# A change to a kernel

A Trainium2 kernel in raw Bass. Each change is traced through the code before it is run; then its result is given, and at the end why.

## The inputs

From the reference program:

~~~python
D_MODEL = 1024
BATCH = 1
SEQ = 256
DEPTH = 2
N_MIXERS = 2
N_CONV_LAYERS = (DEPTH + 1) // 2
N_ATTN_LAYERS = DEPTH // 2
N_HEADS = 16
HEAD_DIM = D_MODEL // N_HEADS
MOBA_BLOCK = 256
MOBA_TOP_K = 3
Q_CHUNK = 64
CONV_WIDTH = 31
D_FF = 4 * D_MODEL
N_MOD = 6
EPS = 1e-6
GRID_W = 64
CTX_LEN = 256
CHUNK = 128
A_WIDTH = 2 * D_MODEL
A_GROUPS = 8
A_GW = A_WIDTH // A_GROUPS
HEAD_DIM_2 = 64
N_HEADS_2 = D_MODEL // HEAD_DIM_2
N_KV_HEADS = N_HEADS_2 // 4
GQA_GROUP = N_HEADS_2 // N_KV_HEADS
B_WIDTH = N_HEADS_2 * HEAD_DIM_2
KV_WIDTH = N_KV_HEADS * HEAD_DIM_2
WINDOW = 128
ATT_BLOCK = 128
BAND = ATT_BLOCK + 2 * WINDOW
ROPE_AXIS_DIM = HEAD_DIM_2 // 2
ROPE_BASE = 10000.0
LN_EPS = 1e-5
NEG_INF = -1e30
_drawn_inputs = setup_inputs
def setup_inputs(seed=0):
    out = dict(first_inputs(seed))
    for name, value in second_inputs(seed + 1).items():
        if name != "x":
            out[name + "_2"] = value
    return out
def setup_inputs(seed=0):
    import zlib
    import numpy as np
    out = dict(_drawn_inputs(seed))
    spreads = {}
    factors = {'conv_b_in': 8.0,
     'conv_dw_b': 7.645,
     'conv_ln_b': 8.0,
     'conv_b_out': 8.0,
     'attn_q_norm_g': 8.0,
     'attn_k_norm_g': 6.382,
     'ctx_2': 8.0,
     'c_ctx_2': 4.108,
     'ada_b_2': 8.0,
     'ln_b_2': 4.027,
     'a_ln_g_2': 8.0,
     'a_ln_b_2': 8.0,
     'a_b_s_2': 8.0,
     'b_w_in_2': 2.703,
     'b_sink_2': 64.0,
     'b_w_out_2': 2.768}
    for name, (base, spread) in spreads.items():
        noise = np.random.default_rng([zlib.crc32(name.encode()), seed]).standard_normal(out[name].shape)
        drawn = base * np.exp(spread * noise) if base else spread * noise
        out[name] = __import__('jax').numpy.asarray(drawn.astype(out[name].dtype))
    for name, factor in factors.items():
        out[name] = (out[name] * factor).astype(out[name].dtype)
    return out
~~~

## The kernel

This version passes the check below. Parts that the changes do not touch are left out, as marked.

~~~python
import math
from contextlib import ExitStack
import numpy as np
import concourse.bass as bass
from concourse import mybir
P = 128
D = 1024
KT = D // P
T = 256
UC = 256
UNIT = KT * UC
RING = 4
SPLITS = 2
PAIRS = 3
HEADS = 16
DH = D // HEADS
# ... lines 17 to 24 left out
EPS = 1e-6
# ... lines 26 to 36 left out
UNITS = []
for j in range(4):
    UNITS += [("conv_a", j), ("conv_g", j)]
CONV_OUT = len(UNITS)
UNITS += [("conv_out", j) for j in range(4)]
MLP0 = len(UNITS)
UNITS += mlp_units(0)
QKV = len(UNITS)
# ... lines 45 to 47 left out
MLP1 = len(UNITS)
# ... lines 49 to 57 left out
MIX_B = len(UNITS)
# ... lines 59 to 62 left out
NW = len(UNITS)
VECTORS = [(block, layer, part) for block, parts in ((1, 6), (2, 3)) for layer in range(2)
           for part in range(parts)]
VEC = {v: i for i, v in enumerate(VECTORS)}
MOD_BEFORE = [0] * NW
# ... lines 68 to 74 stand in the diff
    46, 47, 48, 49, 50, 51, 52, 53,
    55, 56, 62, 64,
    66, 68, 71, 73, 76, 78, 81, 83,
    94, 95, 96, 97,
# ... lines 79 to 136 left out
XU_A = XU_MLP1 + 32
XU_B = XU_A + 32
SET = [KT * i for i in range(12)]
FIRST_OF_SET = {0: 0, CONV_OUT: 1, MLP0: 2, QKV: 3, WO: 4, MLP1: 5, MIX_A: 7, MIX_B: 8, B_OUT: 10}
# ... lines 141 to 155 stand in the diff
for _name, _k in (
    ("ada_b", 96), ("ada_b_2", 48), ("mix_g", 16), ("mlp_g", 16),
    ("conv_b_in", 16), ("conv_dw", STEPS * SHIFTS * KT), ("conv_dw_b", 8), ("conv_ln_g", 8), ("conv_ln_b", 8),
    ("conv_b_out", 8), ("qn_g", 1), ("kn_g", 1), ("ln_g_2", 16), ("ln_b_2", 16), ("a_ln_g", 16),
# ... lines 160 to 174 left out
    return sum(1 for u in UNITS[:w] if u[0] == "w1")
def head_of(k, off):
    return 4 * (2 * (k // 4) + off) + k % 4
def build(nc, stream, cols_in, cond_in, const_in, x_in, ctx_in, ws_in, bs_in, out):
    with ExitStack() as ctx:
        def sb(name, shape, dt=F32):
            return ctx.enter_context(nc.sbuf_tensor(name, shape, dt))
        def sem(name):
            return ctx.enter_context(nc.semaphore(name))
# ... lines 184 to 190 left out
        V = sb("V", [P, 8192])
        HT = sb("HT", [P, KT * T])
# ... lines 193 to 204 left out
        neg_sink = sb("neg_sink", [P, HEADS])
        gain3 = sb("gain3", [P, 2, KT])
        shift3 = sb("shift3", [P, 2, KT])
        mod1 = sb("mod1", [P, 12, KT])
        mod2 = sb("mod2", [P, 6, 2, KT])
        gate_b = sb("gate_b", [P, KT])
        rows = sb("rows", [P, 3, T])
        bst = sb("bst", [P, 4, 4, 6])
# ... lines 213 to 218 stand in the diff
        XH, XL = X_both[:, 0], X_both[:, 1]
        FH, FL = F_both[:, 0], F_both[:, 1]
        def stat_rows(n):
# ... lines 222 to 227 stand in the diff
        slopes = con[0:HEADS, CONST["slopes"]:CONST["slopes"] + 1]
        block_mask = con[:, CONST["block"]:CONST["block"] + CHANS]
        perm = con[:, CONST["perm"]:CONST["perm"] + P]
        alibi = SM[:, 1, 0:3 * P]
# ... lines 232 to 234 left out
        rq = rows[0:HEADS, 0, :]
# ... lines 236 to 238 left out
        def cl(name, i=0, n=1):
            return col[:, COLS[name] + i:COLS[name] + i + n]
        U = V[:, 0:KT * (T + PAD)].rearrange("p (k t) -> p k t", k=KT)
        CV = V[:, 2304:2304 + 2048].rearrange("p (k t) -> p k t", k=KT)
        TS = V[:, 4352:4352 + 2048].rearrange("p (k t) -> p k t", k=KT)
# ... lines 244 to 253 left out
        ROPED = [(Q[:, 2 * j:2 * j + 2, :], Q_hi[:, 2 * j:2 * j + 2, :], Q_lo[:, 2 * j:2 * j + 2, :])
# ... lines 255 to 258 left out
        H = HT[:, :].rearrange("p (k t) -> p k t", k=KT)
# ... lines 260 to 295 left out
        dot_done = sem("dot_done")
        mod_step = sem("mod_step")
        sq_ready = sem("sq_ready")
# ... lines 299 to 304 stand in the diff
        h_scaled = sem("h_scaled")
        h_final = sem("h_final")
        acts_hi = sem("acts_hi")
        acts_lo = sem("acts_lo")
        x_updated = sem("x_updated")
        drained = {"act": sem("drained_act"), "dve": sem("drained_dve"), "x": x_updated,
                   "value": sem("drained_values"),
                   "sum": sem("blocks_summed")}
# ... lines 313 to 315 left out
        diag_ready = sem("diag_ready")
        u_shifted = [sem(f"u_shifted{b}") for b in range(2)]
        conv_summed = sem("conv_summed")
# ... lines 319 to 325 stand in the diff
        f_sq = sem("f_sq")
        f_lo = sem("f_lo")
        q_sum = sem("q_sum")
# ... lines 329 to 374 left out
        roped_hi = sem("roped_hi")
        roped_lo = sem("roped_lo")
        block = ctx.enter_context(nc.Block())
# ... lines 378 to 384 stand in the diff
                c = UNIT * AHEAD[w]
                return [m[:, c:c + UNIT].rearrange("p (k c) -> p k c", k=KT) for m in (FH, FL)]
            return w_hi[:, w % SPLITS], w_lo[:, w % SPLITS]
# ... lines 388 to 395 left out
        def tiles(w, n):
            return pair(w).rearrange("p (i t) -> p i t", i=2)[:, :, 0:n]
        A_OUT_2 = UNITS.index(("a_out", 1, 0))
        @block.sync
        def _(sp):
# ... lines 401 to 403 left out
            for n in range(NS):
# ... lines 405 to 407 left out
                if n in SHIFT_AT:
                    j = SHIFT_AT.index(n)
                    sp.wait_ge(drained["dve"], DRAINED[2 * j + 1][1])
                    if j >= 2:
                        sp.wait_ge(conv_summed, j - 1)
# ... lines 413 to 440 left out
            for k in range(0, KT, 2):
                sp.wait_ge(h_final, k + 2)
                sp.dma_start(out[:, k:k + 2, :], H[:, k:k + 2, :]).then_inc(out_stored, 16)
            sp.wait_ge(out_stored, 16 * (KT // 2))
        @block.scalar
        def _(act):
            A = nc.scalar.activation
            def split_hi(w):
                n = WHERE[w]
                act.wait_ge(slot_loaded[n % RING], 16 * (n // RING + 1))
                if w >= SPLITS:
                    act.wait_ge(unit_done, w - 4 if w in AHEAD else w - SPLITS + 1)
                A(halves(w)[0].rearrange("p k c -> p (k c)"), raw[:, n % RING, :],
                  ACT.Copy).then_inc(weight_hi, 1)
            def squares(n, src, dst, ready, tiles_=range(KT)):
                for k in tiles_:
                    ready(k)
                    A(dst[:, k, :], src[:, k, :], ACT.Square).then_inc(sq_ready, 1)
            def rstd(n):
# ... lines 460 to 469 stand in the diff
                    act.wait_ge(h_scaled, first + k + 1)
                    A(XH[:, k, c:c + T], src[:, k, :], ACT.Identity, bias=bias(k))\
                        .then_inc(acts_hi, 1)
            def modulated_hi(m, src, c, which):
                for k in which:
                    A(XH[:, k, c:c + T], src[:, k, :], ACT.Identity, bias=mod2[:, 0, m, k:k + 1],
                      scale=mod2[:, 1, m, k:k + 1]).then_inc(acts_hi, 1)
            def shift_copies(j):
                act.wait_ge(drained["dve"], DRAINED[2 * j + 1][1])
                if j >= 2:
                    act.wait_ge(conv_summed, j - 1)
# ... lines 481 to 485 left out
            def conv_copy(j):
                act.wait_ge(conv_summed, j + 1)
                for i in range(2):
                    A(CV[:, 2 * j + i, :], conv_bank(j)[:, i, :], ACT.Identity,
                      bias=cl("conv_dw_b", 2 * j + i)).then_inc(conv_copied, 1)
            def copy_block(w):
# ... lines 492 to 499 left out
                elif UNITS[w - 2][0] == "w2" and u[0] in ("w1", "w2"):
                    act.wait_ge(x_updated, X_DONE[w - 2])
                A(dst, tiles(w, 2 * T)[:, :, T:2 * T], ACT.Copy).then_inc(block_copied, 1)
# ... lines 503 to 512 left out
            def drain(w):
# ... lines 514 to 519 left out
                elif w in JOINED:
                    act.wait_ge(drained["sum"], DRAINED[w][1])
                elif w in LAST:
                    act.wait_ge(half_done, LAST.index(w) + 1)
# ... lines 524 to 526 left out
                if kind == "conv_g":
                    j = u[1]
                    for i in range(2):
                        if j >= 1:
                            act.wait_ge(drained["dve"], DRAINED[w - 2][1])
                        A(EV[:, j % 2, i * T:(i + 1) * T], tiles(w, T)[:, i, :], ACT.Sigmoid,
                          bias=cl("conv_b_in", 8 + 2 * j + i)).then_inc(gate_sigmoid, 1)
                elif kind == "conv_out":
# ... lines 535 to 538 left out
                    for i in range(2):
# ... lines 540 to 544 left out
                        ins = A(e[:, i * T:(i + 1) * T], tiles(w, T)[:, i, :], ACT.Identity,
                                bias=gate_b[:, k:k + 1], scale=mod1[:, 2, k:k + 1])
# ... lines 547 to 612 left out
                if kind in ("k", "v"):
                    if w == QKV + 4:
                        act.wait_ge(q_prep, 2)
                        A(rq, rq, ACT.Sqrt).then_inc(q_rstd, 1)
                    if kind == "v" and u[1] == 0:
                        act.wait_ge(k_prep, 2)
                        A(rk, rk, ACT.Sqrt).then_inc(k_rstd, 1)
                    if kind == "v" and u[1] == 2:
                        nc.scalar.preload_act_table(ACT.Exp)
            def attention_1(a, b):
                for p in range(a, b):
                    if 5 <= p < KT + 5:
                        k = p - 5
                        act.wait_ge(alibi_out, k + 1)
                        A(XH[:, k, 0:T], misc[:, k % 2, 0:T], ACT.Copy).then_inc(acts_hi, 1)
                    if p < KT:
                        b = p % 3
                        for off in range(2):
                            for t, (a, c) in enumerate(((0, P), (P, 3 * P))):
                                i = 2 * off + t
                                act.wait_ge(alibi_max, 4 * p + i + 1)
                                A(S1[off][:, b, a:c], S1[off][:, b, a:c], ACT.Exp,
                                  bias=sm[:, b, i:i + 1], scale=-1.0,
                                  accum_out=sm[:, b, 4 + i:5 + i]).then_inc(alibi_exp, 1)
                    if 2 <= p < KT + 2:
                        h = p - 2
                        act.wait_ge(alibi_turned, 2 * h + 1)
                        A(PT1[0][:, h % 2, :], prod[:, 1, 0:3 * P], ACT.Copy).then_inc(alibi_copied_act, 1)
                    if p == KT + 2:
                        split_hi(WO + 1)
            def roped_tiles_hi(a, b):
                for n in range(a, b):
                    src, hi, _ = ROPED[n]
                    act.wait_ge(roped, 3 * (n + 1))
                    A(hi, src, ACT.Copy).then_inc(roped_hi, 1)
            def attention_2(a, b):
                for p in range(a, b):
                    if p == 2:
                        roped_tiles_hi(4, 5)
                    if p >= 6 and p % 2 == 0:
                        k = (p - 6) // 2
                        act.wait_ge(o_gated, k + 1)
                        A(XH[:, k, 0:T], H[:, k, :], ACT.Copy).then_inc(acts_hi, 1)
# ... lines 656 to 670 left out
            def boundary(n):
                if n in (MLP0, QKV, MLP1):
                    i, s, shift = {MLP0: (2, 2, 3), QKV: (3, 3, 6), MLP1: (4, 5, 9)}[n]
                    rstd(i)
                    act.wait_ge(unit_done, n)
                    biased_hi(i, s, lambda k: mod1[:, shift, k:k + 1])
# ... lines 677 to 694 stand in the diff
                    act.wait_ge(row_sums, 1)
                    act.wait_ge(f_lo, 32)
                    A(RSB, misc[:, :, :].rearrange("p a (b c) -> p (a b) c", c=P), ACT.Copy)\
                        .then_inc(row_copied, 1)
                    act.wait_ge(acts_lo, SET[8])
                    A(X[:, :, :], X[:, :, :], ACT.Copy, scale=ALPHA).then_inc(x_scaled, 1)
                elif n == MIX_B:
                    squares(5, X, H, lambda k: act.wait_ge(centred, 8 + k + 1))
# ... lines 703 to 707 left out
            A(cond_t[:, 0, :], cond[:, 0, :], ACT.Sigmoid).then_inc(cond_sigmoid, 1)
            act.wait_ge(params_loaded, 32)
            A(beta_x[:, :], cl("ln_b_2", 0, 8), ACT.Copy, scale=ALPHA).then_inc(beta_ready, 1)
# ... lines 711 to 714 left out
            for s in range(NW + 2):
# ... lines 716 to 743 left out
                if s == COND_2_UNIT - 3:
                    act.wait_ge(cond_loaded, 32)
                    A(cond_t, cond_2, ACT.Sigmoid).then_inc(cond_sigmoid, 1)
                if s == MIX_B + 2:
                    squares(6, C, H2, lambda k: act.wait_ge(centred, 16 + k + 1))
# ... lines 749 to 803 left out
        def _(dve):
            vec = nc.vector
            stt, ts, tt = vec.scalar_tensor_tensor, vec.tensor_scalar, vec.tensor_tensor
            count = {"x": 0, "mod": 0, "dots": 0}
            def split_lo(w):
                n = WHERE[w]
                hi, lo = halves(w)
                dve.wait_ge(weight_hi, w if w in AHEAD else w + 2 if w + 1 in AHEAD else w + 1)
                ins = tt(lo.rearrange("p k c -> p (k c)"), raw[:, n % RING, :],
                         hi.rearrange("p k c -> p (k c)").bitcast(F32), ALU.subtract)
                if w in AHEAD:
                    assert WHERE[w] == WHERE[w - 1] + 1
                    ins.then_inc(ahead_split, 1)
                    dve.wait_ge(ahead_split, sorted(AHEAD).index(w) + 1)
                else:
                    ins.then_inc(unit_consumed, 2 if w + 1 in AHEAD else 1)
# ... lines 820 to 823 left out
            def dots(n, pieces=(0, 1)):
# ... lines 825 to 827 left out
                got = dot[:, vi % 2]
                if quarter == 0 and vi >= 2 and 0 in pieces:
                    dve.wait_ge(mod_step, MOD_DONE[vi - 2])
                for i in pieces:
                    k = 2 * quarter + i
                    w = raw[:, n % RING, i * D:(i + 1) * D]
                    if block_no == 2:
                        vec.tensor_tensor_reduce(scrap, w, cond[:, 0, :], 1.0, 0.0, ALU.mult, ALU.add,
                                                 got[:, 0, k:k + 1]).then_inc(dot_done, 1)
# ... lines 837 to 852 left out
            def finish_vector(vi):
                block_no, layer, part = VECTORS[vi]
                dve.wait_ge(unit_consumed, LAST_CHUNK[vi] + 1)
                if block_no == 1:
                    got = dot[:, vi % 2, 0, :]
                    m = mod1[:, 6 * layer + part, :]
                    b = cl("ada_b", 8 * (6 * layer + part), 8)
                    if part in (1, 4):
                        step(stt(out=m, in0=got, scalar=1.0, in1=b, op0=ALU.add, op1=ALU.add))
                        dve.wait_ge(mod_step, count["mod"])
# ... lines 863 to 865 left out
                    if layer == 0 and part == 2:
                        dve.wait_ge(mod_step, count["mod"])
                        step(tt(gate_b[:, :], m, cl("conv_b_out", 0, 8), ALU.mult))
                else:
                    for i in range(2):
                        got = dot[:, vi % 2, i, :]
# ... lines 872 to 874 left out
                    if (layer, part) == (1, 1):
                        dve.wait_ge(mod_step, count["mod"])
# ... lines 877 to 880 left out
                        dve.wait_ge(mod_step, count["mod"])
# ... lines 882 to 884 left out
            def update_x(ins_of):
                if count["x"] >= 1:
                    dve.wait_ge(x_updated, max(1, count["x"] - 7))
                ins_of().then_inc(x_updated, 1)
                count["x"] += 1
            def centre(n, src):
                m = LN_INDEX[n]
                mu, _, _, bank = stat_rows(n)
                dve.wait_ge(stat_done, MEAN_DONE[n])
                ts(mu, bank[:, T:2 * T], 1.0 / D, None, ALU.mult).then_inc(mean_ready, 1)
# ... lines 895 to 900 stand in the diff
                if n in BY_TOKEN:
                    var, bank = token_rs[:, :], misc[:, :, 0]
# ... lines 903 to 909 stand in the diff
                    dve.wait_ge(conv_summed, 1)
                taps = cl("conv_dw", DIAGS * j, DIAGS)
# ... lines 912 to 923 stand in the diff
                    if k >= a + 1:
                        dve.wait_ge(acts_hi, SET[s] + k)
                        stt(out=XL[:, k - 1, c:c + T], in0=dst[:, k - 1, :], scalar=bias(k - 1),
                            in1=XH[:, k - 1, c:c + T].bitcast(F32), op0=ALU.add, op1=ALU.subtract)\
                            .then_inc(acts_lo, 1)
            def modulate_and_split(s, m, src, c, first, a):
                for k in range(a, a + 3):
                    if k < a + 2:
                        ts(H[:, k, :], src[:, k, :], mod2[:, 1, m, k:k + 1],
                           mod2[:, 0, m, k:k + 1], ALU.mult, ALU.add).then_inc(h_scaled, 1)
                    if k >= a + 1:
                        dve.wait_ge(h_scaled, first + k)
                        dve.wait_ge(acts_hi, SET[s] + k)
                        tt(XL[:, k - 1, c:c + T], H[:, k - 1, :], XH[:, k - 1, c:c + T].bitcast(F32),
                           ALU.subtract).then_inc(acts_lo, 1)
            def join(w):
# ... lines 940 to 945 left out
                tt(dst, tiles(w, T), dst, ALU.add).then_inc(drained["sum"], 1)
            def drain(w):
# ... lines 948 to 970 left out
                elif kind == "w1":
# ... lines 972 to 975 left out
                    tt(fl, ei, fh.bitcast(F32), ALU.subtract).then_inc(f_lo, 1)
                elif kind in ("w2", "wo", "b_out"):
# ... lines 978 to 980 left out
                    for i in range(2):
                        k = 2 * j + i
                        if w in JOINED:
                            dve.wait_ge(drained["sum"], DRAINED[w][1])
                        elif w in LAST and i == 0:
                            dve.wait_ge(half_done, LAST.index(w) + 1)
# ... lines 987 to 1055 left out
            def roped_tiles_lo(a, b):
                for n in range(a, b):
                    src, hi, lo = ROPED[n]
# ... lines 1059 to 1133 left out
            def attention_1(a, b):
                dve.wait_ge(params_loaded, 112)
                for p in range(a, b):
                    if p >= 5 and p < KT + 5:
                        k = p - 5
                        dve.wait_ge(acts_hi, SET[4] + k + 1)
                        tt(XL[:, k, 0:T], misc[:, k % 2, 0:T], XH[:, k, 0:T].bitcast(F32),
                           ALU.subtract).then_inc(acts_lo, 1)
# ... lines 1142 to 1154 left out
                    if 1 <= p <= KT:
                        e = (p - 1) % 3
                        dve.wait_ge(alibi_exp, 4 * p)
                        vec.reciprocal(sm[:, e, 8:12], sm[:, e, 4:8]).then_inc(alibi_inverse, 1)
                        dve.wait_ge(alibi_inverse, p)
                        for t, (a, c) in enumerate(((0, P), (P, 3 * P))):
                            m = S1[0][:, e, a:c]
                            ts(m, m, sm[:, e, 8 + t:9 + t], None, ALU.mult).then_inc(alibi_scaled_dve, 1)
# ... lines 1163 to 1167 left out
            def attention_2(a, b):
                dve.wait_ge(sink_negated, 1)
                for p in range(a, b):
# ... lines 1171 to 1181 left out
                    if 1 <= p <= HEADS:
                        e = (p - 1) % 3
                        dve.wait_ge(pair_exp, 2 * p)
                        vec.reciprocal(sm[:, e, 4:6], sm[:, e, 2:4]).then_inc(pair_inverse, 1)
                        dve.wait_ge(pair_inverse, p)
                        m = S2[0][:, e, 0:512]
                        ts(m, m, sm[:, e, 4:5], None, ALU.mult).then_inc(scaled_dve, 1)
                    if p == 2:
                        roped_tiles_lo(4, 5)
                    if p >= 5 and p % 2 == 1:
                        k = (p - 5) // 2
                        dve.wait_ge(pair_out, 2 * (k + 1))
                        tt(H[:, k, :], misc[:, k % 2, 0:T], SZ[:, k, :], ALU.mult).then_inc(o_gated, 1)
                    if p >= 6 and p % 2 == 0:
                        k = (p - 6) // 2
                        dve.wait_ge(acts_hi, SET[10] + k + 1)
                        tt(XL[:, k, 0:T], H[:, k, :], XH[:, k, 0:T].bitcast(F32), ALU.subtract)\
                            .then_inc(acts_lo, 1)
            def boundary(n):
                if n in (0, MLP0, QKV, MLP1):
                    i, s, scale, shift = {0: (0, 0, 1, 0), MLP0: (2, 2, 4, 3), QKV: (3, 3, 7, 6),
                                          MLP1: (4, 5, 10, 9)}[n]
                    if n:
                        variance(i, EPS)
# ... lines 1206 to 1224 stand in the diff
                elif n == WO:
                    attention_1(2, KT + 6)
                elif n == MIX_B:
                    centre(5, X)
                    variance(5, LN_EPS)
                    scale_and_split(5, 8, X, H, lambda k: gain3[:, 0, k:k + 1],
# ... lines 1231 to 1233 left out
            vec.memset(U[:, :, 0:PAD], 0.0).then_inc(padded, 1)
# ... lines 1235 to 1237 left out
            tt(gqk[:, :], cl("qn_g"), cl("kn_g"), ALU.mult).then_inc(gqk_ready, 1)
            dve.wait_ge(gqk_ready, 1)
            at = 0
            for s in range(NW + 2):
# ... lines 1242 to 1248 left out
                if s < NW:
                    while at < WHERE[s]:
                        dots(at)
                        at += 1
                        if at == 5:
# ... lines 1254 to 1260 stand in the diff
                    dve.wait_ge(mod_step, count["mod"])
                    boundary(0)
                if s - 2 in JOINED:
                    join(s - 2)
# ... lines 1265 to 1285 left out
                if s in (MIX_B + 6, MIX_B + 7):
                    for k in range(4 * (s - (MIX_B + 6)), 4 * (s - (MIX_B + 5))):
                        stt(out=X[:, k, :], in0=X[:, k, :], scalar=cl("ln_g_2", k),
                            in1=stat_rows(5)[2], op0=ALU.mult, op1=ALU.mult).then_inc(x_restored, 1)
                if s > 1 and s - 1 in FIRST_OF_SET:
                    dve.wait_ge(mod_step, max(1, count["mod"]))
# ... lines 1292 to 1299 left out
                if 0 <= s - (CTX_AT + 4) < 4:
                    j = s - (CTX_AT + 4)
                    dve.wait_ge(x_updated, XU_A - 8 + 2 * (j + 1))
                    dve.wait_ge(unit_done, UNITS.index(("w1", 1, 3, 3)) + 1)
                    modulate_and_split(7, 0, X, 0, 48, 2 * j)
            centre(7, X)
            variance(7, LN_EPS)
            dve.wait_ge(rstd_ready, 8)
            for k in range(KT):
                scale_tile(7, k, X, H, lambda k: cl("ln_g_2", 8 + k))
# ... lines 1310 to 1322 stand in the diff
            def early_sums(n, j):
                which = (2 * j, 2 * j + 1)
                if n == 5:
                    for m, src in enumerate((X, C)):
                        sum_tiles(m, T, src,
                                  lambda k: pe.wait_ge(x_updated, XU_A + 16 + 4 * (j + 1)), which)
                elif n == 7:
                    pe.wait_ge(o_gated, KT)
                    sum_tiles(0, T, X, lambda k: pe.wait_ge(x_updated, XU_B + k + 1), which)
                else:
                    for k in which:
                        pe.wait_ge(sq_ready, 8 * n + k + 1)
                        for b in range(2):
                            ins = mm(misc[:, b, 0:1], H[:, k, P * b:P * (b + 1)], ones[:, 0:1],
                                     start=(k == 0), stop=(k == KT - 1), skip_group_check=True)
                    if k == KT - 1:
                        ins.then_inc(stat_done, 1)
            def keep_busy(w, count):
                for _ in range(count):
                    mm(tiles(w, T)[:, 0, :], ones, con[:, 0:T], start=True, stop=True)
# ... lines 1343 to 1356 stand in the diff
                            ins = mm(conv_bank(j)[CHANS * g:CHANS * (g + 1), i, :],
# ... lines 1358 to 1366 stand in the diff
                return mm(out, lhs_lo, rhs_hi, start=False, stop=stop)
            def joined(out, lhs_hi, lhs_lo, rhs, start, stop):
                mm(out.rearrange("p (h t) -> p h t", h=2), lhs_hi, rhs, start=start, stop=stop)
                return mm(out[:, 0:T], lhs_lo, rhs[:, 0, :], start=False, stop=stop, skip_group_check=True)
            def unit(w):
# ... lines 1372 to 1374 left out
                if w >= PAIRS and kind != "a_v":
                    who, n = DRAINED[w - PAIRS]
                    if UNITS[w - PAIRS] == ("a_v", 5):
                        n = 14
                    pe.wait_ge(drained[who], n)
                wh, wl = halves(w)
                s = FIRST_OF_SET.get(w)
# ... lines 1382 to 1390 stand in the diff
                    if s is not None:
                        pe.wait_ge(acts_lo, SET[s] + k + 1)
                if kind == "a_v":
# ... lines 1394 to 1399 left out
                    for t, k in order:
                        if h == 0 and k == 0:
                            if c >= 2:
                                pe.wait_ge(drained["value"], 4 * (c - 2) + value_order(c - 2).index(t) + 1)
# ... lines 1404 to 1606 left out
            def boundary(n):
                if n in (MLP0, QKV, MLP1):
                    for j in (2, 3):
                        early_sums({MLP0: 2, QKV: 3, MLP1: 4}[n], j)
                elif n == CONV_OUT:
# ... lines 1612 to 1620 stand in the diff
                    pe.wait_ge(params_loaded, 112)
                    for g in range(2):
                        ins = mm(misc[:, g, :], ones, WS[:, 4 * g:4 * (g + 1), :], start=True, stop=True)
                    ins.then_inc(row_sums, 1)
                elif n == MIX_B:
# ... lines 1626 to 1653 left out
def _units(f):
# ... lines 1655 to 1657 left out
    rows = np.concatenate([np.arange(DH * h, DH * (h + 1)) for h in order])
# ... lines 1659 to 1661 left out
    A = 2 * D
# ... lines 1663 to 1754 left out
def kernel(**inputs):
# ... lines 1756 to 1774 left out
    got = np.asarray(r.results[0]["out_features"])
    return np.ascontiguousarray(got.transpose(1, 0, 2).reshape(D, T).T)[None]
~~~

## The check

Each version is built for the chip and then run in the instruction-level simulator with its race detector on. The run must end, and the outputs must be finite and agree with the reference within bounds. A version can fail by a data race, a semaphore race, a deadlock, NaN or inf, wrong values, a read of memory that it has not written, or a refusal by the build. The simulator fills memory that was never written with NaN and refuses most reads of bytes that still belong to an earlier tile. The race detector takes semaphore waits and drains, with what follows from them, as order. Queue order serves between TensorE's matmuls and transposes, except in the row-tile case below; on another engine it does not order a compute instruction's write after an earlier compute instruction's read, whatever the distance. It also counts as data races, when nothing orders them, two engines on one PSUM bank and 32-partition quadrant, reads included; two matmuls from different row tiles of one tiling mode into one bank and quadrant; and two Pool instructions in which different Q7 cores both read or both write the same 16 partitions, the cores being counted from each operand's start partition. A wait on an engine's compute instruction covers its earlier compute instructions. Most reads of SBUF or PSUM bytes last written under another tensor's name are refused, padding included.

## Change 1, to the kernel above

~~~diff
--- before.py
+++ after.py
@@ -68,7 +68,7 @@
 MOD_BEFORE[0] = 8
 for s in (
     3, 3, 5, 6, 8, 8, 9, 9,
-    9, 9, 10, 11,
+    9, 10, 11, 12,
     14, 15, 17, 19,
     21, 23, 25, 27, 29, 31, 33, 35,
     37, 39, 41, 42,
@@ -141,15 +141,22 @@
 AHEAD = {MLP0 + 1: 1, QKV + 1: 0, MLP1 + 1: 1}
 BEHIND = (WO + 1, B_OUT + 1)
 LAST = [MLP0 - 1, QKV - 1, MLP1 - 1]
-KEEP_BUSY = {0: 6, CONV_OUT: 16, MLP0: 2, QKV: 2, MLP1: 2, MIX_B: 8}
-BY_TOKEN = (2, 3, 4)
+KEEP_BUSY = {0: 6, CONV_OUT: 2, MLP0: 2, QKV: 2, MLP1: 2, MIX_B: 8}
+FIRST_MEAN = {1: 4}
+BY_TOKEN = (1, 2, 3, 4)
+SPREAD_IN = {CONV_OUT: (1, 6), MLP0: (2, 3), QKV: (3, 3), MLP1: (4, 3)}
 LAST_UPDATE = {}
 for _first, _norm in ((CONV_OUT, 2), (QKV - 4, 3), (WO, 4), (MIX_B - 4, 5), (B_OUT, 7)):
     for j in range(4):
         LAST_UPDATE[_first + j] = (_norm, j)
 LN_INDEX = {1: 0, 5: 1, 6: 2, 7: 3}
-MEAN_DONE = {1: 2, 5: 7, 6: 8, 7: 11}
-STAT_DONE = [1, 3, 4, 5, 6, 9, 10, 12]
+STAT_ORDER = [("var", 0), ("var", 1), ("var", 2), ("var", 3), ("var", 4), ("mean", 5), ("mean", 6), ("var", 5), ("var", 6), ("mean", 7), ("var", 7)]
+MEAN_DONE = {n: STAT_ORDER.index(("mean", n)) + 1 for n in LN_INDEX if n not in FIRST_MEAN}
+STAT_DONE = [STAT_ORDER.index(("var", n)) + 1 for n in range(8)]
+VAR_DONE = [sum(6 if n in FIRST_MEAN else 2 for n in range(m + 1)) for m in range(8)]
+FIRST_INDEX = {n: i for i, n in enumerate(FIRST_MEAN)}
+RS_PAIR = {1: (CONV_OUT + 1) % PAIRS, 5: (MIX_B + 1) % PAIRS, 7: (NW + 1) % PAIRS}
+REST_DONE = {n: sum(3 if m == 1 else 1 for m in FIRST_MEAN if m <= n) for n in FIRST_MEAN}
 LAST_XU = {2: XU_CONV, 3: XU_MLP0 + 24, 4: XU_WO}
 COLS = {}
 _c = 0
@@ -213,6 +220,7 @@
         mv = sb("mv", [P, 4, 2])
         vr = sb("vr", [P, 4])
         token_rs = sb("token_rs", [P, 2])
+        token_d = sb("token_d", [P, 2, 2])
         sm = sb("sm", [P, 3, 12])
         prod = ctx.enter_context(nc.psum_tensor("prod", [P, PAIRS, 1024], F32))
         misc = ctx.enter_context(nc.psum_tensor("misc", [P, 2, 512], F32))
@@ -222,6 +230,9 @@
             if n == 6:
                 return GX[:, 0:T], GX[:, T:2 * T], GX[:, 2 * T:3 * T], misc[:, 1, :]
             return rows[:, 0, :], rows[:, 1, :], rows[:, 2, :], misc[:, 0, :]
+        first_mu, rest = rows[:, 0, :], rows[:, 1, :]
+        def rs_row(n):
+            return prod[:, RS_PAIR[n], 0:T] if n in FIRST_MEAN else misc[:, 0, T:2 * T]
         ident = con[:, CONST["ident"]:CONST["ident"] + P]
         ones = con[:, CONST["ones"]:CONST["ones"] + P]
         head_ones = con[:, CONST["head_ones"]:CONST["head_ones"] + P]
@@ -299,6 +310,14 @@
         stat_done = sem("stat_done")
         mean_ready = sem("mean_ready")
         centred = sem("centred")
+        first_summed = sem("first_summed")
+        rest_added = sem("rest_added")
+        rest_summed = sem("rest_summed")
+        rest_turned = sem("rest_turned")
+        squares_added = sem("squares_added")
+        squares_turned = sem("squares_turned")
+        recentred = sem("recentred")
+        conv_half = sem("conv_half")
         var_prep = sem("var_prep")
         rstd_ready = sem("rstd_ready")
         rstd_spread = sem("rstd_spread")
@@ -319,7 +338,6 @@
         conv_copied = sem("conv_copied")
         padded = sem("padded")
         gate_sigmoid = sem("gate_sigmoid")
-        silu_sigmoid = sem("silu_sigmoid")
         silu_done = sem("silu_done")
         y_ready = sem("y_ready")
         f_hi = sem("f_hi")
@@ -378,7 +396,9 @@
         def pair(w):
             return prod[:, w % PAIRS, :]
         def conv_bank(j):
-            bank = prod[:, 2, 0:2 * T] if j == 2 else misc[:, min(j, 1), :]
+            if j == 3:
+                return tiles(CONV_OUT - 1, T)
+            bank = prod[:, 2, 0:2 * T] if j == 2 else misc[:, j, :]
             return bank.rearrange("p (i t) -> p i t", i=2)
         def halves(w):
             if w in AHEAD:
@@ -460,10 +480,14 @@
                 _, var, rs, _ = stat_rows(n)
                 if n in BY_TOKEN:
                     var = rs = token_rs[:, :]
-                if n not in (2, 3, 4):
+                if n not in (2, 3, 4) and n not in FIRST_MEAN:
                     nc.scalar.preload_act_table(ACT.Sqrt)
-                act.wait_ge(var_prep, 2 * (n + 1))
+                act.wait_ge(var_prep, VAR_DONE[n])
                 A(rs, var, ACT.Sqrt).then_inc(rstd_ready, 1)
+            def square_pairs(n, src, which):
+                for k in which:
+                    act.wait_ge(centred, 8 * LN_INDEX[n] + k + 2)
+                    A(H[:, k:k + 2, :], src[:, k:k + 2, :], ACT.Square).then_inc(sq_ready, 2)
             def biased_hi(n, s, bias, src=H, c=0, first=None, which=range(KT)):
                 first = 8 * n if first is None else first
                 for k in which:
@@ -677,18 +701,18 @@
                 elif n == 0:
                     biased_hi(0, 0, lambda k: mod1[:, 0, k:k + 1])
                 elif n == CONV_OUT:
-                    conv_copy(2)
-                    conv_copy(3)
-                    squares(1, CV, H, lambda k: act.wait_ge(centred, k + 1))
+                    nc.scalar.preload_act_table(ACT.Sqrt)
+                    square_pairs(1, CV, (0, 2, 4))
+                    squares(1, CV, H, lambda k: act.wait_ge(centred, k + 1), (6, 7))
                     rstd(1)
-                    for k in range(KT + 2):
+                    for k in range(KT + 1):
                         if k < KT:
                             act.wait_ge(h_scaled, 8 + k + 1)
-                            A(TS[:, k, :], H[:, k, :], ACT.Sigmoid, bias=cl("conv_ln_b", k))\
-                                .then_inc(silu_sigmoid, 1)
-                        if k >= 2:
-                            act.wait_ge(silu_done, k - 1)
-                            A(XH[:, k - 2, 0:T], TS[:, k - 2, :], ACT.Copy).then_inc(acts_hi, 1)
+                            A(TS[:, k, :], H[:, k, :], ACT.Silu, bias=cl("conv_ln_b", k))\
+                                .then_inc(silu_done, 1)
+                        if k >= 1:
+                            act.wait_ge(silu_done, k)
+                            A(XH[:, k - 1, 0:T], TS[:, k - 1, :], ACT.Copy).then_inc(acts_hi, 1)
                 elif n == WO:
                     attention_1(2, KT + 5)
                 elif n == MIX_A:
@@ -895,6 +919,51 @@
                 dve.wait_ge(mean_ready, m + 1)
                 for k in range(KT):
                     tt(src[:, k, :], src[:, k, :], mu, ALU.subtract).then_inc(centred, 1)
+            def take_first_mean(n, src, count):
+                dve.wait_ge(first_summed, FIRST_INDEX[n] + 1)
+                ts(first_mu, misc[:, 0, T:2 * T], 1.0 / (P * FIRST_MEAN[n]), None, ALU.mult).then_inc(mean_ready, 1)
+                dve.wait_ge(mean_ready, LN_INDEX[n] + 1)
+                for k in range(0, count, 2):
+                    tt(src[:, k:k + 2, :], src[:, k:k + 2, :], first_mu.unsqueeze(1).broadcast_to([P, 2, T]),
+                       ALU.subtract).then_inc(centred, 2)
+            def add_squares(n, which):
+                got = 3 * FIRST_INDEX[n]
+                for i in which:
+                    if i > 0:
+                        dve.wait_ge(squares_added, got + i)
+                    dve.wait_ge(sq_ready, 8 * n + (4, 6, 7)[i])
+                    a, b = ((0, 2), (0, 2), (0, 1))[i]
+                    c = (2, 4, 6)[i]
+                    tt(H[:, a:b, :], H[:, a:b, :], H[:, c:c + b - a, :], ALU.add).then_inc(squares_added, 1)
+            def take_rest_mean(n, src, eps):
+                m = FIRST_INDEX[n]
+                off = misc[:, 1, T:2 * T].unsqueeze(1).broadcast_to([P, 2, T])
+                def recentre(k):
+                    stt(out=src[:, k:k + 2, :], in0=off, scalar=-1.0 / D, in1=src[:, k:k + 2, :],
+                        op0=ALU.mult, op1=ALU.add).then_inc(recentred, 1)
+                done = VAR_DONE[n] - 6
+                mean, less = token_d[:, 0, :], token_d[:, 1, :]
+                dve.wait_ge(squares_turned, m + 1)
+                ts(token_rs[:, :], misc[:, 0, 0:2], 1.0 / D, eps, ALU.mult, ALU.add).then_inc(var_prep, 1)
+                dve.wait_ge(rest_summed, m + 1)
+                recentre(0)
+                dve.wait_ge(rest_turned, m + 1)
+                ts(mean, prod[:, RS_PAIR[n], 0:2], 1.0 / D, None, ALU.mult).then_inc(var_prep, 1)
+                dve.wait_ge(var_prep, done + 2)
+                stt(out=less, in0=mean, scalar=-1.0, in1=mean, op0=ALU.mult, op1=ALU.mult).then_inc(var_prep, 1)
+                dve.wait_ge(var_prep, done + 3)
+                tt(less, less, token_rs[:, :], ALU.add).then_inc(var_prep, 1)
+                dve.wait_ge(var_prep, done + 4)
+                dve.wait_ge(stat_done, STAT_DONE[n])
+                stt(out=token_rs[:, :], in0=prod[:, RS_PAIR[n], 512:514], scalar=1.0 / D, in1=less,
+                    op0=ALU.mult, op1=ALU.add).then_inc(var_prep, 1)
+                dve.wait_ge(var_prep, done + 5)
+                vec.reciprocal(token_rs[:, :], token_rs[:, :]).then_inc(var_prep, 1)
+                for k in (2, 4, 6):
+                    recentre(k)
+            def add_rest(n, src):
+                dve.wait_ge(x_updated, {5: XU_A + 30, 7: XU_B + 8}[n])
+                tt(rest, src[:, 6, :], src[:, 7, :], ALU.add).then_inc(rest_added, 1)
             def variance(n, eps):
                 _, var, _, bank = stat_rows(n)
                 dve.wait_ge(stat_done, STAT_DONE[n])
@@ -903,7 +972,7 @@
                 else:
                     bank = bank[:, 0:T]
                 ts(var, bank, 1.0 / D, eps, ALU.mult, ALU.add).then_inc(var_prep, 1)
-                dve.wait_ge(var_prep, 2 * n + 1)
+                dve.wait_ge(var_prep, VAR_DONE[n] - 1)
                 vec.reciprocal(var, var).then_inc(var_prep, 1)
             def build_blocks(j):
                 if j == 3:
@@ -912,12 +981,14 @@
                 tt(DG[j], block_mask.unsqueeze(1).broadcast_to([P, DIAGS, CHANS]),
                    taps.unsqueeze(2).broadcast_to([P, DIAGS, CHANS]), ALU.mult).then_inc(diag_ready, 1)
             def scale_tile(n, k, src, dst, gain):
+                if n in FIRST_MEAN:
+                    dve.wait_ge(recentred, 4 * FIRST_INDEX[n] + k // 2 + 1)
                 stt(out=dst[:, k, :], in0=src[:, k, :], scalar=gain(k),
-                    in1=misc[:, 0, T:2 * T] if n in BY_TOKEN else stat_rows(n)[2], op0=ALU.mult, op1=ALU.mult).then_inc(h_scaled, 1)
+                    in1=rs_row(n) if n in BY_TOKEN else stat_rows(n)[2], op0=ALU.mult, op1=ALU.mult).then_inc(h_scaled, 1)
             def scale_and_split(n, s, src, dst, gain, bias, c=0, a=0, b=KT):
                 dve.wait_ge(rstd_ready, n + 1)
                 if n in BY_TOKEN:
-                    dve.wait_ge(rstd_spread, n - 1)
+                    dve.wait_ge(rstd_spread, BY_TOKEN.index(n) + 1)
                 for k in range(a, b + 1):
                     if k < b:
                         scale_tile(n, k, src, dst, gain)
@@ -1206,19 +1277,34 @@
                     scale_and_split(i, s, X, H, lambda k: mod1[:, scale, k:k + 1],
                                     lambda k: mod1[:, shift, k:k + 1])
                 elif n == CONV_OUT:
-                    centre(1, CV)
-                    variance(1, EPS)
-                    dve.wait_ge(rstd_ready, 2)
-                    for k in range(KT + 3):
+                    def take_conv(k):
+                        stt(out=CV[:, k, :], in0=conv_bank(k // 2)[:, k % 2, :], scalar=cl("conv_dw_b", k),
+                            in1=first_mu, op0=ALU.add, op1=ALU.subtract).then_inc(centred, 1)
+                        dve.wait_ge(centred, k + 1)
+                    dve.wait_ge(conv_copied, 4)
+                    take_first_mean(1, CV, 4)
+                    dve.wait_ge(conv_summed, 3)
+                    take_conv(4)
+                    take_conv(5)
+                    tt(rest, CV[:, 4, :], CV[:, 5, :], ALU.add).then_inc(rest_added, 1)
+                    split_lo(CONV_OUT + 1)
+                    add_squares(1, (0, 1))
+                    dve.wait_ge(conv_half, 1)
+                    take_conv(6)
+                    dve.wait_ge(rest_added, 1)
+                    tt(rest, rest, CV[:, 6, :], ALU.add).then_inc(rest_added, 1)
+                    add_squares(1, (2,))
+                    dve.wait_ge(conv_summed, 4)
+                    take_conv(7)
+                    dve.wait_ge(rest_added, 2)
+                    tt(rest, rest, CV[:, 7, :], ALU.add).then_inc(rest_added, 1)
+                    take_rest_mean(1, CV, EPS)
+                    dve.wait_ge(rstd_spread, 1)
+                    for k in range(KT + 2):
                         if k < KT:
                             scale_tile(1, k, CV, H, lambda k: cl("conv_ln_g", k))
-                        if 1 <= k < KT + 1:
-                            i = k - 1
-                            dve.wait_ge(silu_sigmoid, i + 1)
-                            stt(out=TS[:, i, :], in0=H[:, i, :], scalar=cl("conv_ln_b", i),
-                                in1=TS[:, i, :], op0=ALU.add, op1=ALU.mult).then_inc(silu_done, 1)
-                        if k >= 3:
-                            i = k - 3
+                        if k >= 2:
+                            i = k - 2
                             dve.wait_ge(acts_hi, SET[1] + i + 1)
                             tt(XL[:, i, 0:T], TS[:, i, :], XH[:, i, 0:T].bitcast(F32),
                                ALU.subtract).then_inc(acts_lo, 1)
@@ -1254,7 +1340,7 @@
                             variance(0, EPS)
                     if s in BESIDE:
                         dots(BESIDE[s], (0,))
-                    if s not in AHEAD and s not in BEHIND:
+                    if s not in AHEAD and s not in BEHIND and s != CONV_OUT + 1:
                         split_lo(s)
                     at += 2 if s in BESIDE else 1
                 if s == 0:
@@ -1310,13 +1396,31 @@
         @block.tensor
         def _(pe):
             mm = nc.tensor.matmul
-            def sum_tiles(bank, c, src, ready, which=range(KT)):
+            def sum_tiles(bank, c, src, ready, which=range(KT), count=KT, done=stat_done):
                 for k in which:
                     ready(k)
                     ins = mm(misc[:, bank, c:c + T], ones, src[:, k, :], start=(k == 0),
-                             stop=(k == KT - 1), skip_group_check=True)
-                if k == KT - 1:
-                    ins.then_inc(stat_done, 1)
+                             stop=(k == count - 1), skip_group_check=True)
+                if k == count - 1:
+                    ins.then_inc(done, 1)
+            def token_columns(n):
+                def column(out, src, b, start, stop):
+                    return mm(out[:, b:b + 1], src[:, P * b:P * (b + 1)], ones[:, 0:1], start=start, stop=stop)
+                m = FIRST_INDEX[n]
+                pe.wait_ge(squares_added, 3 * (m + 1))
+                for b in range(2):
+                    for k in range(2):
+                        ins = column(misc[:, 0, 0:2], H[:, k, :], b, k == 0, k == 1)
+                ins.then_inc(squares_turned, 1)
+                pe.wait_ge(rest_added, REST_DONE[n])
+                mm(misc[:, 1, T:2 * T], ones, rest, start=True, stop=True).then_inc(rest_summed, 1)
+                for b in range(2):
+                    ins = column(prod[:, RS_PAIR[n], 0:2], rest, b, True, True)
+                ins.then_inc(rest_turned, 1)
+                pe.wait_ge(sq_ready, 8 * (n + 1))
+                for b in range(2):
+                    ins = column(prod[:, RS_PAIR[n], 512:514], H[:, KT - 1, :], b, True, True)
+                ins.then_inc(stat_done, 1)
             def sum_squares(n, src, which=range(KT)):
                 sum_tiles(1 if n == 6 else 0, 0, src,
                           lambda k: pe.wait_ge(sq_ready, 8 * n + k + 1), which)
@@ -1343,14 +1447,12 @@
             def spread_rstd(n):
                 pe.wait_ge(rstd_ready, n + 1)
                 for b in range(2):
-                    ins = mm(misc[:, 0, T + P * b:T + P * (b + 1)], token_rs[:, b:b + 1].broadcast_to([P, P]),
+                    ins = mm(rs_row(n)[:, P * b:P * (b + 1)], token_rs[:, b:b + 1].broadcast_to([P, P]),
                              ident, start=True, stop=True)
                 ins.then_inc(rstd_spread, 1)
             def conv(j):
                 pe.wait_ge(diag_ready, j + 1)
                 pe.wait_ge(u_shifted[j % 2], 16 * SHIFTS * SHIFTS * (j // 2 + 1))
-                if j == 3:
-                    pe.wait_ge(conv_copied, 4)
                 for i in range(2):
                     for q in range(STEPS):
                         for g in range(SHIFTS):
@@ -1358,9 +1460,12 @@
                                      DG[j][:, SHIFTS * (STEPS * i + q) + g, :],
                                      U4[j % 2][:, i, g, SHIFTS * q:SHIFTS * q + T],
                                      start=(q == 0), stop=(q == STEPS - 1), skip_group_check=True)
+                    if j == 3 and i == 0:
+                        ins.then_inc(conv_half, 1)
                 ins.then_inc(conv_summed, 1)
             def conv_sums(j):
-                sum_tiles(0, T, CV, lambda k: pe.wait_ge(conv_copied, 2 * (j + 1)), (2 * j, 2 * j + 1))
+                sum_tiles(0, T, CV, lambda k: pe.wait_ge(conv_copied, 2 * (j + 1)), (2 * j, 2 * j + 1),
+                          FIRST_MEAN[1], first_summed)
             def three(out, lhs_hi, lhs_lo, rhs_hi, rhs_lo, start, stop):
                 mm(out, lhs_hi, rhs_hi, start=start, stop=False)
                 mm(out, lhs_hi, rhs_lo, start=False, stop=False)
@@ -1382,9 +1487,10 @@
                 if kind == "b_k":
                     pe.wait_ge(acts_lo, SET[10])
                 keep_busy(w, KEEP_BUSY.get(w, 0))
-                if w in (MLP0, QKV, MLP1):
-                    spread_rstd({MLP0: 2, QKV: 3, MLP1: 4}[w])
-                    keep_busy(w, 3)
+                if w in SPREAD_IN:
+                    n, count = SPREAD_IN[w]
+                    spread_rstd(n)
+                    keep_busy(w, count)
                 if w == 0:
                     pe.wait_ge(unit_consumed, WHERE[0] + 1)
                 def ready(k):
@@ -1612,9 +1718,7 @@
                     conv(2)
                     conv_sums(1)
                     conv(3)
-                    conv_sums(2)
-                    conv_sums(3)
-                    sum_squares(1, H)
+                    token_columns(1)
                 elif n == WO:
                     attention_1(2, KT + 4)
                 elif n == MIX_A:
~~~

### Trace

1. Hunks in order.
- MOD_BEFORE list: one row goes 9,9,10,11 → 9,10,11,12. KEEP_BUSY[8] goes 16 → 2. New tables are FIRST_MEAN, SPREAD_IN, STAT_ORDER, VAR_DONE, FIRST_INDEX, RS_PAIR and REST_DONE, and BY_TOKEN gains 1.
- New SBUF `token_d` [P,2,2], names `first_mu`/`rest` on `rows`, and `rs_row`.
- Eight semaphores added, `silu_sigmoid` removed.
- `conv_bank(3)` moves from misc bank 1 to `tiles(CONV_OUT - 1, T)`.
- ACT: `rstd`, `square_pairs`, and a CONV_OUT boundary with Silu and no conv_copy(2)/(3).
- DVE: `take_first_mean`, `add_squares`, `take_rest_mean`, `add_rest`, indices in `variance` and `scale_and_split`, a recentred wait and the `rs_row` operand in `scale_tile`, the CONV_OUT boundary, and `split_lo(9)` moved inside it.
- PE: `sum_tiles` arguments, `token_columns`, `spread_rstd` target, `conv(3)` without its conv_copied wait, `conv_half`, SPREAD_IN, and the boundary.

2. Stream order. UNITS gives CONV_OUT=8 and, by four conv_out units, MLP0=12. The list length is unchanged. If each entry is a modulation chunk ahead of that unit (the consuming line is left out), chunks 8,8,9,9 and 9,10,11,12 are both done by unit 12, whose norm is the first that needs them. No entry is 13, so `assert WHERE[w] == WHERE[w - 1] + 1` holds for 13.

3. Can the deferred split_lo(9) deadlock? It waits weight_hi 10. In the earlier code DVE ran split_lo(9) before `centre(1, CV)`, and ACT's boundary needed centred, so ACT's split_hi(9) already precedes ACT's boundary. The slot is loaded after earlier chunks are consumed. Before split_lo(9), DVE needs conv_copied 4, first_summed 1 and conv_summed 3. Shift j=3 is needed only afterwards, for conv_half. The lo half 9%2=1 was unit 7's, and the unit_done wait of 8 in split_hi(9) covers it through weight_hi. The value of SHIFT_AT is left out; consumption stops at most one unit sooner than before, while WHERE[9] and WHERE[10] also move one earlier.

4. conv(3)'s bank: 7%3=1, so prod[:,1,0:256] and prod[:,1,512:768], two banks. Could unit 7's drain still be reading? PE waits `u_shifted[1]` at its full j=3 count, and those shifts are issued after `drained["dve"]` reaches DRAINED[7]. That drain needs the sigmoid output of unit 7. The removed conv_copied wait guarded misc bank 1 only. PE has also waited conv_copied 4 in conv_sums(1) before conv(3).

5. conv_half rides on the last i=0 matmul. take_conv(6) reads bank prod1 low while PE writes prod1 high, so the banks differ. take_conv(4) and (5) read prod[:,2,0:512] after conv_summed 3; PE is then in prod1. The next PE write to that bank is keep_busy(8,...), since 8%3=2. token_columns' wait on rest_added 3 comes after all take_conv calls, which closes it.

6. First mean. conv_sums adds k=0..3 into misc[:,0,256:512], stop at k=3, first_summed=1. `1/(128*4)` is right. DVE has conv_copied 4 for the ACT writes, and first_summed covers PE's reads of CV before the in-place subtraction. centred goes 2, 4, then 5,6,7,8. ACT waits 2,4,6,7,8, matching. sq_ready reaches 10,12,14,15,16.

7. add_squares: waits 12, 14, 15; H[0:2]+=H[2:4], H[0:2]+=H[4:6], H[0]+=H[6], each with a wait on the previous squares_added. Tiles 0..6 are covered, and H[7] goes separately after sq_ready 16. rest: CV4+CV5 after centred 6, then CV6, then CV7, each waiting for rest_added; the total 3 equals REST_DONE[1]. Its old user, norm 0's var row, finished before rstd_ready.

8. PSUM in token_columns. Columns go to misc[:,0,0:2]; DVE's read of first_mu's sum in that bank precedes squares_added 3. The rest sum goes to misc[:,1,256:512], whose ACT readers ended at conv_copied 4. RS_PAIR[1]=9%3=0, so prod[:,0,0:2] and 512:514: unit 6's data was drained before DVE's boundary. The start flags of b=0 and b=1 share a bank, but each group is complete before the next opens; the Trainium skill's PSUM page says the clear removes bits, not data. DVE reads misc0 while PE writes misc1, then prod0 low while PE writes prod0 high: separate banks each time.

9. var_prep: norm 0 leaves 2. Increments: token_rs 3, mean 4, less 5, less+token_rs 6, token_rs 7, reciprocal 8. Waits 4,5,6,7 precede their consumers, and VAR_DONE[1]=8. Later norms add 2 each, as `variance` expects with VAR_DONE[n]-1. STAT_ORDER drops one stat_done event: var1=2, var2=3, var5=8, var7=11, each one less than before.

10. Values: the first four tiles sum to zero after centring, so rest/D is the whole remaining mean. Variance is E[x²]−mean²+eps. recentre subtracts rest/D.

11. recentre writes CV. Do ACT's squares still read it? recentre(0) follows squares_turned, hence sq_ready 15; recentre(2), (4), (6) follow stat_done 2, hence sq_ready 16. DVE's own reads for rest are covered by rest_summed. scale_tile waits recentred k//2+1, values 1..4. In `recentre`, in0 is the sole PSUM operand.

12. Spread: rstd_ready 2 comes after the DVE reads of prod0. PE writes prod[:,0,0:256]; the second keep_busy(8,6) writes prod2. Scale reads prod0. Unit 9, also pair 0, follows unit 8, which waits on acts_lo up to SET[1]+8=16, after all scaling. rstd_spread indices are 1,2,3,4 in PE order. Overwriting H is ordered behind PE's reads by rstd_spread 1.

13. Silu loop: ACT k=0..8, copy of k-1 behind silu_done k. DVE k=0..9, XL of k-2 behind acts_hi 8+i+1. At DVE k=2, ACT has h_scaled 10 for its k=1 and posts acts_hi 9; at k=9 ACT's k=8 supplies the last. No circle. silu(H+b) equals the former product; the Trainium skill's ScalarE page lists Silu. Simulator support for it is not shown.

14. Does early squaring into H hit another view? The lines placing DG and U4 are left out. ACT's first write follows first_summed, after conv(2), so only a view used by conv(3) would matter, and nothing printed places one in HT. Space grows by 16 bytes in SBUF, and semaphores by seven net.

15. Every printed count and bank closes. The riskiest new access is conv(3) writing unit 7's pair with no drain wait of its own, closed by the u_shifted wait that rests on DRAINED[7]. What remains is the unseen placement of DG/U4 and the build's or simulator's handling of Silu. The forecast is a pass.

Verdict before the run: it passes the check (chance of passing: 77 in 100).

### Result

The version passed the check. It also gave the right result on a Trainium2 chip.

## Why change 1 passed

A near version failed with a data race:

~~~text
PsumBankConflict: PSUM bank conflict (core 0): DVE READ(prod) and the earlier PE WRITE(prod) both use PSUM bank 0, partitions 0-31, and nothing orders them: the earlier instruction is PE instruction #635 and engine DVE is only synchronized with PE instructions through #626.
Prior Instruction I-5167 :  PE Matmult out=[dt.float32@prod_set+256:[[3072, 32], [1, 256]]] in=[dt.float32@F_both_set+5240:[[8192, 128], [1, 256]], dt.float32@C_set+1280:[[2048, 128], [1, 32]]] start_tensor_calc=False stop_tensor_calc=False tile_size=(128, 32) tile_position=(0, 0) 
[cut]
~~~

From that version to this one (the hunks that bear on the fault; 5 others are left out):

~~~diff
--- before.py
+++ after.py
@@ -395,5 +397,7 @@
             return prod[:, w % PAIRS, :]
         def conv_bank(j):
-            bank = prod[:, 2 if j == 2 else 0, 0:2 * T] if j >= 2 else misc[:, j, :]
+            if j == 3:
+                return tiles(CONV_OUT - 1, T)
+            bank = prod[:, 2, 0:2 * T] if j == 2 else misc[:, j, :]
             return bank.rearrange("p (i t) -> p i t", i=2)
         def halves(w):
~~~

The riskiest overlap is the handoff inside `conv(3)`. PE posts `conv_half` after the i=0 matmuls and goes on with i=1, while DVE runs `take_conv(6)`, which reads the i=0 result. `conv_half` orders only the i=0 matmuls, so the two halves must not share a bank.

`return tiles(CONV_OUT - 1, T)` ensures this. Unit 7 has pair 7%3=1 and `tiles` splits the pair at column 512. The halves are therefore `prod[:,1,0:256]` and `prod[:,1,512:768]`, in two 2 KiB banks.

In the near version `conv_bank(3)` was `prod[:, 0, 0:2 * T]`, one bank. The message shows a Matmult into `prod_set+256`, 256 columns wide, on 32 partitions, with start and stop False: an i=1 conv matmul. DVE was ordered only through PE #626, and the write is #635. The message does not name the DVE instruction; it is likely `take_conv(6)`, with #626 the `conv_half` matmul.

The deciding rule comes from the check and the message: two engines on one PSUM bank and quadrant need an order, even at disjoint columns. The Trainium skill's PSUM page states the same for the chip.

Reuse of unit 7's pair is held by the `u_shifted` wait, since the j=3 shifts follow `DRAINED[2 * j + 1]`. `conv_summed` 4 covers `take_conv(7)`.

The trace in hindsight. Step 5 decided it: `take_conv(6)` reads the low bank while PE writes the high one. Step 4 gave the right banks and the drain that guards them. 

Steps 2, 3 and 14 rested partly on left-out lines: the `MOD_BEFORE` loop, `SHIFT_AT`, and where `DG` and `U4` lie. The passing run settles the first two for this version, and settles Silu too, in the simulator and on the chip. For the third, the near message shows a conv matmul reading `F_both_set` and `C_set`, which supports step 14's view that HT is not among conv(3)'s operands.

To carry over. When a consumer is released halfway through a matmul sequence, compare the bank and quadrant it reads with those the remaining matmuls still write; disjoint columns in one bank are not enough.
